# A change to a kernel

A Trainium2 kernel in Tile. Each change is traced through the code before it is run; then its result is given, and at the end why.

## The inputs

From the reference program:

~~~python
D_MODEL = 1024
BATCH = 1
SEQ = 2048
DEPTH = 1
HEAD_DIM = 64
N_Q_HEADS = 8
N_KV_HEADS = 2
Q_PER_KV = N_Q_HEADS // N_KV_HEADS
ATTN_WIDTH = N_Q_HEADS * HEAD_DIM
KV_WIDTH = N_KV_HEADS * HEAD_DIM
WINDOW = 128
ATTN_BLOCK = 128
ROPE_THETA = 10000.0
SSM_HEADS = 8
SSM_HEAD_DIM = 64
SSM_WIDTH = SSM_HEADS * SSM_HEAD_DIM
SSM_GROUPS = 2
HEADS_PER_GROUP = SSM_HEADS // SSM_GROUPS
D_STATE = 128
CONV_WIDTH = 4
CHUNK = 128
CONV_CH = SSM_WIDTH + 2 * SSM_GROUPS * D_STATE
MIX_WIDTH = ATTN_WIDTH + SSM_WIDTH
IN_PROJ = ATTN_WIDTH + 2 * KV_WIDTH + SSM_WIDTH + CONV_CH + SSM_HEADS
D_FF = -(-8 * D_MODEL // (3 * 256)) * 256
N_MOD = 6
EPS = 1e-6
kernel_name = "hymba_swa_sink_ssd_adaln_layer"
~~~

The reference program's inputs, by name, type and shape:

~~~text
x: float32 [1, 2048, 1024]
c: float32 [1, 1024]
positions: int32 [1, 2048]
w_ada: float32 [1, 1024, 6144]
b_ada: float32 [1, 6144]
norm1_w: float32 [1, 1024]
w_in: float32 [1, 1024, 2312]
conv_w: float32 [1, 4, 1024]
conv_b: float32 [1, 1024]
dt_bias: float32 [1, 8]
a_log: float32 [1, 8]
d_skip: float32 [1, 8]
attn_sinks: float32 [1, 8]
ssm_norm_w: float32 [1, 512]
w_out: float32 [1, 1024, 1024]
norm2_w: float32 [1, 1024]
w_gate_up: float32 [1, 1024, 5632]
w_down: float32 [1, 2816, 1024]
final_norm_w: float32 [1024]
~~~

## The kernel

This version passes the check below. Parts that the changes do not touch are left out, as marked.

~~~python
import math
from contextlib import ExitStack
import numpy as np
import concourse.bass as bass
import concourse.tile as tile
from concourse import mybir
from concourse.masks import make_identity
from concourse._compat import with_exitstack
F32 = mybir.dt.float32
F32R = mybir.dt.float32r
I32 = mybir.dt.int32
AF = mybir.ActivationFunctionType
ALU = mybir.AluOpType
P = 128
S = 2048
D = 1024
KT = D // P
T = 512
NB = S // T
NT = T // P
FF = 2816
NF = FF // P
G = 4
# ... lines 24 to 30 stand in the diff
TWO_PI_1 = 6.25
TWO_PI_2 = float((np.float32(2 * math.pi - 6.25).view(np.int32) & np.int32(-4096)).view(np.float32))
# ... lines 33 to 36 left out
def hymba_layer(ctx, tc, xT, crow, pos, wada, vecs, rows, wq, wkv, wz, wx, wo, wgu, wd4, wd2, outT):
    nc = tc.nc
    cst = ctx.enter_context(tc.tile_pool(name="cst", bufs=1))
    wt = ctx.enter_context(tc.tile_pool(name="wt", bufs=1))
    fw = ctx.enter_context(tc.tile_pool(name="fw", bufs=1))
    mixing, projecting = ExitStack(), ExitStack()
    sb = mixing.enter_context(tc.tile_pool(name="mix", bufs=1, side="right"))
    xp = projecting.enter_context(tc.tile_pool(name="mxp", bufs=1))
    ip = projecting.enter_context(tc.tile_pool(name="inp", bufs=1))
    pp = ctx.enter_context(tc.tile_pool(name="pp", bufs=1, space=bass.MemoryType.PSUM))
    dr = ctx.enter_context(tc.tile_pool(name="dr", bufs=1, space=bass.MemoryType.DRAM))
    def big(tag, bufs, dt=F32, pool=sb):
        return pool.tile([P, T], dt, name=tag, tag=tag, bufs=bufs)
    def pair(tag, bufs, dt=F32R, pool=sb):
        two = pool.tile([P, 2, T], dt, name=tag, tag=tag, bufs=bufs)
        return two[:, 0, :], two[:, 1, :]
    def bank(tag, bufs):
        return pp.tile([P, T], F32, name=tag, tag=tag, bufs=bufs)
    def dense():
        return bank("d", 4)
    def side_bank(i):
# ... lines 58 to 63 stand in the diff
        def m1(self):
            return small([P, 2 * P], "m1", self.n1, pool=self.pool)
        def m2(self):
# ... lines 67 to 79 stand in the diff
    nc.sync.dma_start(row, rows.broadcast_to([P, 32]))
    posi = const([P, S // P], "posi", I32, pool=ip)
# ... lines 82 to 86 left out
    ident = const([P, P], "ident", pool=cst)
    make_identity(nc, ident)
    ones = const([P, P], "ones", pool=cst)
# ... lines 90 to 113 left out
    def silu_c(i):
        cs, th = csil[:, i * T:(i + 1) * T], big("s", 3, pool=fw)
        nc.scalar.activation(th, cs, AF.Tanh, scale=0.5)
        nc.vector.scalar_tensor_tensor(cs, th, 1.0, cs, ALU.add, ALU.mult)
    mod = const([P, 48], "mod", pool=cst)
    part = const([P, 48], "part", pool=ip)
    def ada(i, m):
        w = m().rearrange("p h t -> p (h t)").bitcast(F32)
        nc.sync.dma_start(w, wada[i])
        nc.vector.tensor_tensor_reduce(w, w, csil, 0.5, b_ada[:, i:i + 1], ALU.mult, ALU.add, mod[:, i:i + 1])
    def ada_later(i):
        halves = [slice(0, T), slice(T, D)]
# ... lines 126 to 132 stand in the diff
            nc.vector.tensor_tensor_reduce(w, w, csil[:, hs], 0.5, src, ALU.mult, ALU.add, dst)
        yield
    dsh = const([P, 4], "dsh", pool=cst)
    scl1 = const([P, 8], "scl1", pool=ip)
    scl2 = const([P, 8], "scl2", pool=cst)
    sh1, gate1, sh2, gate2 = (mod[:, i * 8:(i + 1) * 8] for i in (0, 2, 3, 5))
    cos = const([P, S // P, HALF], "cos", pool=ip)
    sin = const([P, S // P, HALF], "sin", pool=ip)
    def rope_tables():
        posf = const([P, S // P], "posf", pool=ip)
        nc.vector.tensor_copy(posf, posi)
        ang = big("s", 3, pool=fw)
# ... lines 145 to 151 stand in the diff
            nc.vector.tensor_scalar(k, k, ROUND, turn, ALU.subtract, ALU.subtract)
            nc.vector.scalar_tensor_tensor(r, k, -TWO_PI_1, ang, ALU.mult, ALU.add)
            nc.vector.scalar_tensor_tensor(r, k, -TWO_PI_2, r, ALU.mult, ALU.add)
# ... lines 155 to 160 stand in the diff
        nc.vector.tensor_scalar(a.bitcast(I32), ms.bitcast(I32), 1, None, ALU.logical_shift_right)
        nc.vector.tensor_scalar(y.bitcast(I32), a.bitcast(I32), -1.0, float(0x5F3759DF), ALU.mult, ALU.add)
        if eng is nc.gpsimd:
            eng.tensor_scalar(xh, ms, -0.5, 0.0, ALU.mult, ALU.add)
            for _ in range(3):
                eng.tensor_tensor(a, y, y, ALU.mult)
                eng.tensor_tensor(b, a, xh, ALU.mult)
                eng.tensor_scalar(a, b, 1.0, 1.5, ALU.mult, ALU.add)
                eng.tensor_tensor(y, a, y, ALU.mult)
            return
        for _ in range(3):
# ... lines 172 to 174 left out
    def split(x, into):
        hi, lo = into
        nc.scalar.activation(hi, x, AF.Copy)
        split.last = nc.vector.tensor_tensor(lo, x, hi.bitcast(F32), ALU.subtract)
        return hi, lo
    split_d = {}
    def weight(src, n, key, store):
        two = wt.tile([P, 2, 528], F32R, name="w", tag="w", bufs=SPLIT)
        hi, lo = two[:, 0, :n], two[:, 1, :n]
        if key in split_d:
            nc.sync.dma_start(two[:, :, :n].bitcast(F32), split_d[key])
            return hi, lo
        raw = wt.tile([P, 528], F32, name="raw", tag="raw", bufs=RAW)
        nc.sync.dma_start(raw[:, :n], src)
        nc.scalar.activation(hi, raw[:, :n], AF.Copy)
# ... lines 190 to 197 stand in the diff
        mm3.last = nc.tensor.matmul(out, alo, bhi, start=False, stop=last)
    def square_into(acc, x, first, eng=nc.gpsimd, tmp=tmp):
        if first:
            nc.scalar.activation(acc, x, AF.Square)
        else:
            sq = tmp()[:, 0:x.shape[1]]
            nc.scalar.activation(sq, x, AF.Square)
            eng.tensor_tensor(acc, acc, sq, ALU.add)
    def rstd(acc, eng=nc.vector, st=None):
# ... lines 207 to 212 stand in the diff
        y = small([P, NT], "rstd", 5, pool=cst)[:, 0:n]
        rsqrt(y, ms, n, eng)
        return y
    def spread(y, eng=nc.vector, bc=None):
        dg, n = tmp(), y.shape[1]
        for t in range(n):
            spread.last = eng.tensor_scalar(dg[:, t * P:(t + 1) * P], ident, y[:, t:t + 1], 0.0, ALU.mult, ALU.add)
        bc = (norm_bank() if bc is None else bc)[:, 0:n * P]
        nc.tensor.matmul(bc, ones, dg[:, 0:n * P], start=True, stop=True)
        return bc
    def modulated(x, bc, scale, shift, into):
        h = tmp()
# ... lines 225 to 231 stand in the diff
        load_x.last = nc.sync.dma_start(x, xT[b, d])
        return x
    def halved(two):
        return two[:, 0, :], two[:, 1, :]
# ... lines 236 to 251 stand in the diff
    xs_d = [dr.tile([8, P, T], F32, name=f"xs{b}") for b in range(NB)]
    dt_of = {}
    def staged():
        return small([P, 256], "so", 4, pool=ip)
    def rope(dst, src, heads, gt):
        s4 = src.rearrange("p (h two j) -> p h two j", two=2, j=HALF)
        d4 = dst.rearrange("p (h two j) -> p h two j", two=2, j=HALF)
        tm = big("s", 3, pool=fw)[:, :heads * 64]
        t4 = tm.rearrange("p (h two j) -> p h two j", two=2, j=HALF)
        c = cos[:, gt, :].unsqueeze(1).broadcast_to([P, heads, HALF])
        s = sin[:, gt, :].unsqueeze(1).broadcast_to([P, heads, HALF])
        for i in range(2):
            nc.vector.tensor_tensor(d4[:, :, i, :], s4[:, :, i, :], c, ALU.mult)
# ... lines 265 to 276 stand in the diff
                    ts = slice(t * P, (t + 1) * P)
                    mm3(out, h[k][0][:, ts], h[k][1][:, ts], whi[:, cs], wlo[:, cs],
                        k == 0 and i % per == 0, k == KT - 1 and i % per == per - 1)
            if kp < KT // 2 - 1 and (per == 2 or kp % 2):
                yield
# ... lines 282 to 291 stand in the diff
                        ts = slice(t * P, (t + 1) * P)
                        for c in range(2):
                            cs = slice(e * 256, e * 256 + 256)
                            mm3(qb[t][:, c * 256:c * 256 + 256], h[k][0][:, ts], h[k][1][:, ts],
                                ws[c][0][:, cs], ws[c][1][:, cs], k == 0 and c == 0, k == KT - 1 and c == 1)
                yield
# ... lines 298 to 320 stand in the diff
            ps = dense()
# ... lines 322 to 328 stand in the diff
                    mm3(ps, whi[:, ws], wlo[:, ws], h[k][0], h[k][1], k == 0, k == KT - 1)
            cin = small([P, T + 3], "cin", 2, pool=ip)
            nc.gpsimd.tensor_copy(cin[:, 0:3], halo[:, c, :])
            nc.scalar.copy(cin[:, 3:T + 3], ps)
            nc.gpsimd.tensor_copy(halo[:, c, :], cin[:, T:T + 3])
            cv, th, o = big("s", 3, pool=fw), big("s", 3, pool=fw), big("sx", 2, pool=ip)
            nc.scalar.activation(cv, cin[:, 0:T], AF.Identity, scale=conv_w[:, c, 0:1], bias=conv_b[:, c:c + 1])
            nc.scalar.activation(th, cin[:, 1:1 + T], AF.Copy, scale=conv_w[:, c, 1:2])
            nc.vector.scalar_tensor_tensor(cv, ps, conv_w[:, c, 3:4], cv, ALU.mult, ALU.add)
            nc.vector.scalar_tensor_tensor(th, cin[:, 2:2 + T], conv_w[:, c, 2:3], th, ALU.mult, ALU.add)
# ... lines 339 to 353 stand in the diff
    carry = {"state": None}
    neg_a = const([P, 8], "neg_a")
    k_ring = const([P, 2, 2, 2, P], "k_ring", F32R)
    v_ring = const([P, 4 * 192 + 64], "v_ring", F32R)
    nc.gpsimd.memset(k_ring.bitcast(F32), 0.0)
    nc.gpsimd.memset(v_ring.bitcast(F32), 0.0)
    def steps(b):
        x32 = dt_of[b].rearrange("p t h -> p (t h)")
        scr = tmp()
        u, r, s2, po, av = (scr[:, i * NT * 8:(i + 1) * NT * 8] for i in range(5))
        dt, a = small([P, NT, 8], "dtv", 1), av.rearrange("p (t h) -> p t h", h=8)
        dtf, af = dt.rearrange("p t h -> p (t h)"), a.rearrange("p t h -> p (t h)")
        nc.vector.scalar_tensor_tensor(u, x32, -1.0, x32, ALU.mult, ALU.max)
        nc.scalar.activation(u, u, AF.Exp, scale=-1.0)
        nc.vector.tensor_scalar(r, u, 2.0, None, ALU.add)
        nc.vector.reciprocal(r, r)
        nc.vector.tensor_tensor(u, u, r, ALU.mult)
        nc.vector.tensor_tensor(s2, u, u, ALU.mult)
        nc.vector.tensor_scalar(po, s2, 1.0 / 17, None, ALU.mult)
        for n in (15, 13, 11, 9, 7, 5, 3):
            nc.vector.scalar_tensor_tensor(po, po, 1.0 / n, s2, ALU.add, ALU.mult)
        nc.vector.scalar_tensor_tensor(po, po, 1.0, u, ALU.add, ALU.mult)
        nc.vector.tensor_scalar(u, x32, 0.0, None, ALU.max)
        nc.vector.scalar_tensor_tensor(dtf, po, 2.0, u, ALU.mult, ALU.add)
        nc.vector.tensor_tensor(a, dt, neg_a.unsqueeze(1).broadcast_to([P, NT, 8]), ALU.mult)
        ahi = small([P, NT, 8], "ahi", 1, F32R)
        alo = small([P, NT, 8], "alo", 1)
        nc.vector.tensor_copy(ahi, a)
        nc.vector.tensor_tensor(alo, a, ahi.bitcast(F32), ALU.subtract)
        yield
        ps = bank("st", 1)
        nc.tensor.matmul(ps[:, 0:32], upper, af, start=True, stop=True)
        nc.tensor.matmul(ps[:, 32:64], later, af, start=True, stop=True)
        nc.tensor.matmul(ps[:, 64:96], ones, af, start=True, stop=True)
        ex = small([P, 3, NT, 8], "ex", 1)
        nc.scalar.activation(ex.rearrange("p k t h -> p (k t h)"), ps[:, 0:96], AF.Exp)
        return dt, ahi, alo, ex
# ... lines 391 to 394 left out
    def attentions(b, m):
        late = []
        def values_of(sms, slots, t):
            got = {}
            def turn(j):
                if j % 2 == 0:
                    got["pT"] = [m.m4().rearrange("p h t -> p (h t)").rearrange("p (b j k) -> p b j k", b=4, j=2)
                                 for _ in range(2)]
                transposed(sms[j], got["pT"], len(slots), j % 2)
            def sums(half):
                if half == 0:
# ... lines 406 to 420 stand in the diff
            nc.tensor.transpose(ps[:, 0:P], kv[:, 0:P], ident)
            for r in range(2):
                rs = slice(r * 64, (r + 1) * 64)
                nc.scalar.copy(k_ring[rs, 0, slot, r, :], ps[rs, 0:P])
                nc.vector.tensor_tensor(k_ring[rs, 1, slot, r, :], ps[rs, 0:P],
                                        k_ring[rs, 0, slot, r, :].bitcast(F32), ALU.subtract)
            ps = bank("at", 1)
# ... lines 428 to 432 left out
            nc.vector.scalar_tensor_tensor(qlo, ps, 0.125, qhi.bitcast(F32), ALU.mult, ALU.subtract)
            st = small([P, 4, 8], "ast", 1)
            yield
            sms = []
            for j in range(4):
                if held:
                    held[0](j)
# ... lines 440 to 445 stand in the diff
                    if j == 1:
                        yield
            load_values(kv, slot)
            if held:
                yield
            held = values_of(sms, slots, t)
        for j in range(4):
            held[0](j)
# ... lines 454 to 469 left out
        for i, slot in enumerate(slots):
# ... lines 471 to 493 left out
    def transposed(sm, pT, ns, at):
        ps = bank("at", 1)
# ... lines 496 to 498 left out
        ps = ps[:, :2 * P * ns].rearrange("p (b k) -> p b k", k=P)
        hi, lo = (pT[i][:, 0:2 * ns, at, :] for i in range(2))
        nc.scalar.activation(hi, ps, AF.Copy)
        nc.vector.tensor_tensor(lo, ps, hi.bitcast(F32), ALU.subtract)
    def values(out, pT, slots, half):
        po = bank("am", 1)[:, 0:2 * P]
        for s, slot in enumerate(slots):
            for r in range(2):
                b = 2 * s + r
                vhi, vlo = (v_ring[:, at:at + P] for at in (slot * 192 + r * 64, (2 + slot) * 192 + r * 64))
# ... lines 509 to 516 stand in the diff
            hs, u = slice(4 * g, 4 * g + 4), m.m4()
            uhi, ulo = u[:, 0, :], u[:, 1, :]
# ... lines 519 to 523 left out
        def decays(u, cbt):
            sg = bank("sm", 1)
            nc.tensor.matmul(sg, later_r, u[0], start=True, stop=False)
            nc.tensor.matmul(sg, later_r, u[1], start=False, stop=True)
            dm = m.m2()
# ... lines 529 to 532 left out
        def turned(y, o, ts):
            ps = bank("st", 1)
            for c in range(4):
                nc.tensor.transpose(ps[:, c * P:(c + 1) * P], y[:, c * P:(c + 1) * P], ident)
# ... lines 537 to 548 stand in the diff
            ps = bank("st", 1)
            for c in range(4):
                nc.tensor.transpose(ps[:, c * P:(c + 1) * P], x[c], ident)
            xdt, xsd, xdte = m.m2(), m.m2(), m.m2()
# ... lines 553 to 555 left out
            ps = bank("sm", 1)
# ... lines 557 to 575 left out
            if old is not None:
                y = m.m2()
                yo = bank("st", 1)
# ... lines 579 to 581 left out
                nc.vector.tensor_tensor(by_head(y), by_head(yo), bc64(ecs), ALU.mult)
                nc.gpsimd.tensor_tensor(y, y, xsd, ALU.add)
# ... lines 584 to 589 stand in the diff
                                 xdte[:, g * 256:(g + 1) * 256], start=True, stop=True)
            new = big("state", 2)
            if old is not None:
                nc.gpsimd.tensor_tensor(by_head(new), by_head(old), bc64(etot), ALU.mult)
                nc.vector.tensor_tensor(new, new, st, ALU.add)
            else:
                nc.vector.tensor_copy(new, st)
            carry["state"] = new
            yield
            yd = bank("sm", 1)
# ... lines 600 to 605 left out
            o = m.m2()
            for g in range(2):
# ... lines 608 to 613 stand in the diff
                gs = slice(g * 256, (g + 1) * 256)
                nc.scalar.activation(y[:, gs], y[:, gs], AF.Copy, scale=rs[:, g:g + 1])
            out = (y, o, ts)
            yield
# ... lines 618 to 655 stand in the diff
        flip[0] += 1
        eng = nc.vector if flip[0] % 2 else nc.gpsimd
        eng.tensor_tensor(lo, x, hi.bitcast(F32), ALU.subtract)
    def halves(x, eng):
        two = wt.tile([P, 2, 528], F32R, name="w", tag="w", bufs=SPLIT)
        hi, lo = two[:, 0, 0:T], two[:, 1, 0:T]
        nc.scalar.activation(hi, x, AF.Copy)
        eng.tensor_tensor(lo, x, hi.bitcast(F32), ALU.subtract)
# ... lines 664 to 668 left out
    def operands(s, ops, bp, bc):
# ... lines 670 to 672 left out
        for k in range(4):
# ... lines 674 to 682 left out
            for name, i, j in (("b11", 0, 0), ("b21", 1, 0), ("b22", 1, 1)):
                hi, lo = ops[name][k]
                nc.scalar.activation(hi, h[i, j], AF.Identity, bias=sh[i])
                nc.vector.scalar_tensor_tensor(lo, h[i, j], sh[i], hi.bitcast(F32), ALU.add, ALU.subtract)
            def keep(name, x):
                hi, lo = ops[name][k]
# ... lines 689 to 756 left out
    def down(b, dn, x_pool):
# ... lines 758 to 762 left out
        for g in range(6):
            n = G if g < 5 else NF - 5 * G
            act = []
            for i in range(n):
                a = tmp()
                nc.sync.dma_start(a, act_d[b // 2][g * G + i, b % 2])
                hi, lo = pair("a", 8, pool=dn)
# ... lines 770 to 772 left out
            def columns(c, ts, w, at, sq=None):
                ps = dense()[:, ts]
                for i in range(n):
                    wc = slice(at + i * P, at + (i + 1) * P)
                    hi, lo = act[i]
# ... lines 778 to 782 left out
            if g < 5:
                for c in range(KT):
                    if g == 0:
                        residual()
                    columns(c, slice(0, T), halves(load_w(wd4[g, c]), nc.gpsimd if c % 2 else nc.vector), 0)
                    if g == 0 and c in (0, 2):
                        norm_of_block_before(b)
                    yield
# ... lines 791 to 797 stand in the diff
                    bc = spread(y, bc=side_bank(3))
                    for d in range(KT):
                        x, o = x2[d][:, ts], tmp()[:, ts]
                        nc.vector.scalar_tensor_tensor(o, x, fw_[:, d:d + 1], bc, ALU.mult, ALU.mult)
                        (nc.scalar if b == NB - 1 and d % 2 else nc.sync).dma_start(outT[b, d][:, ts], o)
                    yield
                for part in range(parts):
                    ts = slice(part * T // parts, (part + 1) * T // parts)
# ... lines 806 to 808 left out
                    if parts > 1:
                        drain(final(ts))
                    else:
                        finish_of[b] = final(ts)
    def norm_of_block_before(b):
        if b - 1 in finish_of:
            with tc.issue_after(mm3.last.ins):
                next(finish_of[b - 1], None)
    def drain(side):
# ... lines 818 to 853 stand in the diff
    def rest_of_ada():
        for i in (*range(16, 24), *range(32, 40), *range(24, 32), *range(40, 48)):
            yield from ada_later(i)
            if i == 39:
                nc.vector.scalar_tensor_tensor(scl2, mod[:, 32:40], 1.0, n2w, ALU.add, ALU.mult)
# ... lines 859 to 873 stand in the diff
            while sides and next(sides[0], sides) is sides:
                sides.pop(0)
    def beside(main, ratio):
        for i, _ in enumerate(main):
            yield i
            tick(ratio)
    def run(main, ratio):
        drain(beside(main, ratio))
    def finish(last):
        while last in sides:
            if next(sides[0], sides) is sides:
                sides.pop(0)
    def both(*gens):
        live = list(gens)
        while live:
            for g in list(live):
                if next(g, g) is g:
# ... lines 891 to 962 stand in the diff
            yield from quad(s, f, ops, banks(f))
    with tc.tile_pool(name="b0", bufs=1, reuse_waits="tile") as bp:
        ops = {}
        drain(operands(0, ops, bp, bcs))
        drain(beside(quads(0, ops, lambda f: [dense() for _ in range(4)]), RATIO_UP))
        finish(sides[-1] if sides else None)
    mixing.close()
# ... lines 970 to 976 stand in the diff
            if not sides:
                break
    with tc.tile_pool(name="b1", bufs=1, reuse_waits="tile") as bp:
        ops = {}
        sides.append(operands(1, ops, bp, [spread(y_of[2 + j], bc=side_bank(j)) for j in range(2)]))
        last = sides[-1]
        drain(beside(rest, 0.25))
        finish(last)
        for i, _ in enumerate(quads(1, ops, lambda f: [side_bank(i) if f % 2 else dense() for i in range(4)])):
            if i in (0, 2):
                norm_of_block_before(2)
    drain(down(2, dn, dn))
    x3 = ctx.enter_context(tc.tile_pool(name="x3", bufs=1, reuse_waits="tile"))
    drain(down(3, dn, x3))
_OUTS = [((1, S, D), "float32")]
def _layout(x, c, positions, w_ada, b_ada, norm1_w, w_in, conv_w, conv_b, dt_bias, a_log, d_skip, attn_sinks,
# ... lines 993 to 1015 left out
    wo = w_out[0]
# ... lines 1017 to 1030 left out
def kernel(**inputs):
# ... lines 1032 to 1037 left out
    got = r.results[0]["out_0_dram"]
    return np.ascontiguousarray(got.transpose(0, 3, 1, 2)).reshape(1, S, D)
~~~

## The check

Each version is built for the chip and then run in the instruction-level simulator with its race detector on. The run must end, and the outputs must be finite and agree with the reference within bounds. A version can fail by a data race, a semaphore race, a deadlock, NaN or inf, wrong values, a read of memory that it has not written, or a refusal by the build. The simulator fills memory that was never written with NaN and refuses most reads of bytes that still belong to an earlier tile. Tile gives a tile its slot at its first write; tiles of one tag take their slots in the order in which the code first writes them, while other ready work may be reordered; a deadlock over slots is found when the kernel is built.

## Change 1, to the kernel above

~~~diff
--- before.py
+++ after.py
@@ -24,7 +24,7 @@
 EPS = 1e-6
 NEG = -1e30
 RAW, SPLIT = 5, 6
-TMP, M1, M2, M4 = 9, 3, 8, 4
+TMP, M1, M2, M4 = 8, 3, 8, 4
 MIX, RATIO_UP = 1.1, 0.6
 HALF = 32
 ROPE_THETA = 10000.0
@@ -58,6 +58,8 @@
         return bank(("am", "at", "sm", "st")[i], 1)
     def tmp():
         return big("t", TMP, pool=fw)
+    def sums():
+        return big("acc", 1, pool=fw)
     class tiles:
         def __init__(self, pool, n1, n2, n4):
             self.pool, self.n1, self.n2, self.n4 = pool, n1, n2, n4
@@ -67,13 +69,13 @@
             return big("m2", self.n2, pool=self.pool)
         def m4(self):
             return self.pool.tile([P, 2, T], F32R, name="m4", tag="m4", bufs=self.n4)
-    common, extra = tiles(sb, M1, M2, M4), tiles(xp, 3, 10, 4)
+    common, extra = tiles(sb, M1, M2, M4), tiles(xp, 3, 9, 4)
     def norm_bank():
         return dense()
     def small(shape, name, bufs=2, dt=F32, pool=sb):
         return pool.tile(shape, dt, name=name, tag=name, bufs=bufs)
-    def const(shape, name, dt=F32, pool=sb):
-        return pool.tile(shape, dt, name=name, tag=name, bufs=1)
+    def const(shape, name, dt=F32, pool=sb, bufs=1):
+        return pool.tile(shape, dt, name=name, tag=name, bufs=bufs)
     vec = const([P, 116], "vec", pool=cst)
     nc.sync.dma_start(vec, vecs)
     row = const([P, 32], "row")
@@ -126,7 +128,7 @@
         ws = [big("aw", 2, pool=ip) for _ in halves]
         for w, hs in zip(ws, halves):
             nc.sync.dma_start(w, wada[i, :, hs])
-        for _ in range(3):
+        for _ in range(4):
             yield
         m, pt = mod[:, i:i + 1], part[:, i:i + 1]
         for w, hs, src, dst in zip(ws, halves, (b_ada[:, i:i + 1], pt), (pt, m)):
@@ -145,7 +147,7 @@
         ang3 = ang.rearrange("p (t j) -> p t j", j=HALF)
         nc.vector.tensor_tensor(ang3, posf.unsqueeze(2).broadcast_to([P, S // P, HALF]),
                                 invf.unsqueeze(1).broadcast_to([P, S // P, HALF]), ALU.mult)
-        for dst, turn in ((sin, 0.0), (cos, 0.25)):
+        def one(dst, turn):
             k, r = big("s", 3, pool=fw), big("s", 3, pool=fw)
             nc.vector.tensor_scalar(k, ang, 1.0 / (2 * math.pi), turn, ALU.mult, ALU.add)
             nc.vector.tensor_scalar(k, k, ROUND, None, ALU.add)
@@ -155,6 +157,10 @@
             nc.vector.scalar_tensor_tensor(r, k, -TWO_PI_3, r, ALU.mult, ALU.add)
             nc.vector.tensor_scalar(r, r, PI_IN, -PI_IN, ALU.min, ALU.max)
             nc.scalar.activation(dst.rearrange("p t j -> p (t j)"), r, AF.Sin)
+        one(sin, 0.0)
+        yield
+        one(cos, 0.25)
+        yield
     def rsqrt(y, ms, n, eng=nc.vector, tag="rsq", pool=cst):
         scr = small([P, 3, n], tag, 1, pool=pool)
         a, b, xh = (scr[:, i, :] for i in range(3))
@@ -190,8 +196,52 @@
         nc.gpsimd.tensor_tensor(lo, raw[:, :n], hi.bitcast(F32), ALU.subtract)
         if store:
             split_d[key] = dr.tile([P, 2, n], F32, name="w_" + "_".join(str(k) for k in key))
-            nc.sync.dma_start(split_d[key], two[:, :, :n].bitcast(F32))
+            put(split_d[key], two[:, :, :n].bitcast(F32), 3)
         return hi, lo
+    pending, mixer_phase = [], [True]
+    def put(dst, src, ticks):
+        if mixer_phase[0]:
+            pending.append([ticks, lambda: nc.sync.dma_start(dst, src)])
+        else:
+            nc.sync.dma_start(dst, src)
+    def plan():
+        def query(b):
+            for i in range(8):
+                c, kp = (i % 2, i // 2) if b == 0 else (i // 4, i % 4)
+                yield wq[c][kp], 512, (f"q{c}", kp), b == 1
+        def key_value(b):
+            for i in range(8):
+                yield wkv[i % 4], 528, ("kv", i % 4), b == 1 and i > 3
+        def conv_gate(b):
+            for c in range(8):
+                for half in range(2):
+                    yield wx[c, half], T, ("x", c, half), b == 0
+            for i in range(8):
+                yield wz[i // 4][i % 4], 512, (f"z{i // 4}", i % 4), b == 0
+        def output(b):
+            for c in range(8):
+                for half in range(2):
+                    yield wo[c, half], T, ("o", c, half), b == 0
+        for b in range(3):
+            yield from query(b)
+            yield from key_value(b)
+            yield from conv_gate(b)
+        yield from output(0)
+        yield from query(3)
+        yield from key_value(3)
+        yield from output(1)
+        yield from conv_gate(3)
+    planned, ahead = plan(), []
+    def fetch(n):
+        for _ in range(n):
+            spec = next(planned, None)
+            if spec is not None:
+                ahead.append(weight(*spec))
+    def take_w(n=1):
+        fetch(n - len(ahead))
+        got = [ahead.pop(0) for _ in range(n)]
+        fetch(SPLIT - n - len(ahead))
+        return got
     def mm3(out, ahi, alo, bhi, blo, first, last):
         nc.tensor.matmul(out, ahi, bhi, start=first, stop=False)
         nc.tensor.matmul(out, ahi, blo, start=False, stop=False)
@@ -207,6 +257,8 @@
         st, n = norm_bank() if st is None else st, acc.shape[1] // P
         for t in range(n):
             nc.tensor.matmul(st[:, 2 * t:2 * t + 2], acc[:, t * P:(t + 1) * P], ones[:, 0:2], start=True, stop=True)
+        return root_of(st, n, eng)
+    def root_of(st, n, eng=nc.vector):
         ms = small([P, NT], "ms", 1, pool=cst)[:, 0:n]
         nc.vector.tensor_scalar(ms, st[:, 0:2 * n].rearrange("p (t k) -> p t k", k=2)[:, :, 0], 1.0 / D, EPS,
                                 ALU.mult, ALU.add)
@@ -225,7 +277,7 @@
         nc.vector.scalar_tensor_tensor(h, x, scale, bc, ALU.mult, ALU.mult)
         hi, lo = into
         nc.scalar.activation(hi, h, AF.Identity, bias=shift)
-        nc.vector.scalar_tensor_tensor(lo, h, shift, hi.bitcast(F32), ALU.add, ALU.subtract)
+        modulated.last = nc.vector.scalar_tensor_tensor(lo, h, shift, hi.bitcast(F32), ALU.add, ALU.subtract)
         return hi, lo
     def load_x(b, d):
         x = tmp()
@@ -236,16 +288,28 @@
     def operand():
         return pair("hl", 12, pool=ip)
     def norm1(b, h):
-        acc = tmp()
+        acc, xs = sums(), []
         for d in range(KT):
-            square_into(acc, load_x(b, d), d == 0)
-        yield
+            xs.append(load_x(b, d))
+            yield
+            if d:
+                square_into(acc, xs[d - 1], d == 1)
+        square_into(acc, xs[-1], False)
+        for _ in range(3):
+            yield
         y = rstd(acc)
-        yield
-        bc = spread(y)
+        for _ in range(4):
+            yield
+        bc, ps = const([P, T], "bc", pool=ip, bufs=1), spread(y)
+        nc.scalar.copy(bc, ps)
+        xs = [load_x(b, 0), load_x(b, 1)]
+        yield
+        yield
         for d in range(KT):
-            h.append(modulated(load_x(b, d), bc, scl1[:, d:d + 1], sh1[:, d:d + 1], operand()))
-        yield
+            if d + 2 < KT:
+                xs.append(load_x(b, d + 2))
+            h.append(modulated(xs[d], bc, scl1[:, d:d + 1], sh1[:, d:d + 1], operand()))
+            yield
     q_d = [dr.tile([P, T], F32, name=f"q{t}") for t in range(S // P)]
     z_d = [dr.tile([P, T], F32, name=f"z{t}") for t in range(S // P)]
     kv_d = [dr.tile([P, 2 * P], F32, name=f"kv{t}") for t in range(S // P)]
@@ -265,12 +329,12 @@
             nc.vector.tensor_tensor(t4[:, :, i, :], s4[:, :, 1 - i, :], s, ALU.mult)
         for i, op in ((0, ALU.subtract), (1, ALU.add)):
             nc.gpsimd.tensor_tensor(d4[:, :, i, :], d4[:, :, i, :], t4[:, :, i, :], op)
-    def tokens(b, h, name, srcs, n, toks):
+    def tokens(h, n, toks):
         per = 2 if n == 256 else 1
         banks = [dense() for _ in range(len(toks) // per)]
         plan = [(i, t, banks[i // per][:, i % per * n:i % per * n + n]) for i, t in enumerate(toks)]
         for kp in range(KT // 2):
-            whi, wlo = weight(srcs[kp], 2 * n, (name, kp), b == (0 if name[0] == "z" else 1) and toks[-1] == NT - 1)
+            (whi, wlo), = take_w()
             for e in range(2):
                 k, cs = 2 * kp + e, slice(e * n, (e + 1) * n)
                 for i, t, out in plan:
@@ -282,10 +346,9 @@
         return [(t, out) for _, t, out in plan]
     def queries(b, h):
         if b == 0:
-            qb = [dense() for _ in range(NT)]
+            qb = [side_bank(2), side_bank(3), dense(), dense()]
             for kp in range(KT // 2):
-                ws = first_ws[kp] if kp < len(first_ws) else [weight(wq[c][kp], 512, (f"q{c}", kp), False)
-                                                              for c in range(2)]
+                ws = take_w(2)
                 for e in range(2):
                     k = 2 * kp + e
                     for t in range(NT):
@@ -298,23 +361,23 @@
             for t, ps in enumerate(qb):
                 q = extra.m2()
                 rope(q, ps, 8, t)
-                nc.sync.dma_start(q_d[t], q)
+                put(q_d[t], q, 1)
             return
         for part in range(2):
-            for t, ps in (yield from tokens(b, h, f"q{part}", wq[part], 256, range(NT))):
+            for t, ps in (yield from tokens(h, 256, range(NT))):
                 q = staged()
                 rope(q, ps, 4, b * NT + t)
-                nc.sync.dma_start(q_d[b * NT + t][:, part * 256:part * 256 + 256], q)
+                put(q_d[b * NT + t][:, part * 256:part * 256 + 256], q, 1)
             yield
     def keys_values(b, h):
         dt_of[b] = small([P, NT, 8], "dt", 3)
         for half in range(2):
-            for t, ps in (yield from tokens(b, h, "kv", wkv, 264, (2 * half, 2 * half + 1))):
+            for t, ps in (yield from tokens(h, 264, (2 * half, 2 * half + 1))):
                 kv = staged()
                 rope(kv[:, 0:P], ps[:, 0:P], 2, b * NT + t)
                 nc.scalar.copy(kv[:, P:2 * P], ps[:, P:2 * P])
                 nc.vector.tensor_tensor(dt_of[b][:, t, :], ps[:, 2 * P:2 * P + 8], dt_bias, ALU.add)
-                nc.sync.dma_start(kv_d[b * NT + t], kv)
+                put(kv_d[b * NT + t], kv, 1)
             yield
     def convolved(b, h):
         for c in range(8):
@@ -322,7 +385,7 @@
             for half in range(2):
                 if half:
                     yield
-                whi, wlo = weight(wx[c, half], T, ("x", c, half), b == 0)
+                (whi, wlo), = take_w()
                 for i in range(4):
                     k = 4 * half + i
                     ws = slice(i * P, (i + 1) * P)
@@ -339,15 +402,15 @@
             nc.gpsimd.tensor_tensor(cv, cv, th, ALU.add)
             nc.scalar.activation(th, cv, AF.Tanh)
             nc.vector.scalar_tensor_tensor(o, th, 1.0, cv, ALU.add, ALU.mult)
-            nc.sync.dma_start(xs_d[b][c], o)
+            put(xs_d[b][c], o, 2)
             yield
     def gated(b, h):
         for part in range(2):
-            for t, ps in (yield from tokens(b, h, f"z{part}", wz[part], 256, range(NT))):
+            for t, ps in (yield from tokens(h, 256, range(NT))):
                 z, th = staged(), big("s", 3, pool=fw)[:, 0:256]
                 nc.scalar.activation(th, ps, AF.Tanh, scale=0.5)
                 nc.vector.scalar_tensor_tensor(z, th, 1.0, ps, ALU.add, ALU.mult)
-                nc.sync.dma_start(z_d[b * NT + t][:, part * 256:part * 256 + 256], z)
+                put(z_d[b * NT + t][:, part * 256:part * 256 + 256], z, 1)
             yield
     spill = [dr.tile([8, P, T], F32, name=f"mix{b}") for b in range(NB)]
     mid = [dr.tile([8, P, T], F32, name=f"mid{b}") for b in range(NB)]
@@ -406,15 +469,19 @@
                     got["out"] = m.m2()
                 values(got["out"], got["pT"], slots, half)
                 if half:
-                    nc.sync.dma_start(spill[b][0:4, :, t * P:(t + 1) * P].rearrange("c p t -> p c t"),
-                                      got["out"].rearrange("p (c t) -> p c t", c=4))
+                    put(spill[b][0:4, :, t * P:(t + 1) * P].rearrange("c p t -> p c t"),
+                        got["out"].rearrange("p (c t) -> p c t", c=4), 2)
             return turn, sums
-        held = None
+        def load(t):
+            q, kv = m.m2(), m.m1()
+            nc.sync.dma_start(kv, kv_d[b * NT + t])
+            nc.sync.dma_start(q, q_d[b * NT + t])
+            return q, kv
+        held, nxt = None, load(0)
+        yield
+        yield
         for t in range(NT):
-            gt = b * NT + t
-            q, kv = m.m2(), m.m1()
-            nc.sync.dma_start(kv, kv_d[gt])
-            nc.sync.dma_start(q, q_d[gt])
+            gt, (q, kv) = b * NT + t, nxt
             slot = gt % 2
             slots = [slot] if gt == 0 else [1 - slot, slot]
             ps = bank("am", 1)
@@ -440,6 +507,8 @@
                 sms.append(scores(m, st, qhi, qlo, slots, j))
                 if j == 3:
                     probabilities(st, sms, slots)
+                if j == 2 and t + 1 < NT:
+                    nxt = load(t + 1)
                 yield
                 if held and j % 2:
                     held[1](j // 2)
@@ -509,8 +578,22 @@
                 phi, plo = (pT[i][:, b].rearrange("p j q -> p (j q)") for i in range(2))
                 mm3(po, vhi, vlo, phi, plo, b == 0, b == 2 * len(slots) - 1)
         nc.scalar.copy(out[:, half * 2 * P:(half + 1) * 2 * P], po)
-    def ssds(b, stepping, m):
+    def ssds(b, m):
+        def load_xs(t):
+            xl = m.m4().bitcast(F32).rearrange("p h t -> p (h t)").rearrange("p (c t) -> p c t", c=8)
+            nc.sync.dma_start(xl, xs_d[b][:, :, t * P:(t + 1) * P].rearrange("c p t -> p c t"))
+            return xl
+        def load_z(t):
+            z = m.m2()
+            nc.sync.dma_start(z, z_d[b * NT + t])
+            return z
+        stepping = steps(b)
+        next(stepping)
+        next_xs, next_z = load_xs(0), load_z(0)
+        yield
+        yield
         dt, ahi, alo, ex = yield from stepping
+        yield
         ub = upper.unsqueeze(1).broadcast_to([P, 4, P])
         dst, out = spill[b], None
         def factors(t, g):
@@ -537,12 +620,10 @@
             o3 = o.rearrange("p (c t) -> p c t", c=4)
             for c in range(4):
                 nc.scalar.activation(o3[:, c, :], ps[:, c * P:(c + 1) * P], AF.Copy, scale=snw[:, c:c + 1])
-            nc.sync.dma_start(dst[4:8, :, ts].rearrange("c p t -> p c t"), o3)
+            put(dst[4:8, :, ts].rearrange("c p t -> p c t"), o3, 2)
         for t in range(NT):
             ts = slice(t * P, (t + 1) * P)
-            xl, z = m.m4().bitcast(F32).rearrange("p h t -> p (h t)").rearrange("p (c t) -> p c t", c=8), m.m2()
-            nc.sync.dma_start(xl, xs_d[b][:, :, ts].rearrange("c p t -> p c t"))
-            nc.sync.dma_start(z, z_d[b * NT + t])
+            xl, z = next_xs, next_z
             x = [xl[:, c, :] for c in range(8)]
             ecs, edte, etot = (ex[:, i, t, :] for i in range(3))
             u = factors(t, 0)
@@ -584,6 +665,8 @@
             else:
                 y = xsd
             yield
+            if t + 1 < NT:
+                next_xs = load_xs(t + 1)
             st = bank("st", 1)
             for g in range(2):
                 nc.tensor.matmul(st[:, g * 256:(g + 1) * 256], btok[:, g * P:(g + 1) * P],
@@ -608,6 +691,8 @@
                 nc.scalar.activation(o[:, g * 256:(g + 1) * 256], y[:, g * 256:(g + 1) * 256], AF.Square,
                                      accum_out=ss[:, g:g + 1])
             nc.vector.tensor_scalar(ss, ss, 1.0 / 256, EPS, ALU.mult, ALU.add)
+            if t + 1 < NT:
+                next_z = load_z(t + 1)
             rs = small([P, 2], "rs", 2)
             rsqrt(rs, ss, 2, nc.gpsimd, "rss", sb)
             for g in range(2):
@@ -618,38 +703,37 @@
         yield
         turned(*out)
         yield
-    def out_proj(b, y_of, into, bank_of, norm=None):
-        mix = []
+    def mixed(b, c, into):
+        m = tmp()
+        nc.sync.dma_start(m, spill[b][c])
+        return split(m, into)
+    def out_proj(b, y_of, mix, bank_of, weights, norm):
+        acc = sums()
         for c in range(KT):
-            m = tmp()
-            nc.sync.dma_start(m, spill[b][c])
-            mix.append(split(m, into(c)))
-            if c % 4 == 3:
-                yield
-        acc = tmp()
-        for c in range(KT):
-            ps = bank_of(c)
+            ps, x = bank_of(c), tmp()
+            nc.sync.dma_start(x, xT[b, c])
             for half in range(2):
                 if half:
                     yield
-                whi, wlo = weight(wo[c, half], T, ("o", c, half), b == 0)
+                whi, wlo = weights(c, half)
                 for i in range(4):
                     k = 4 * half + i
                     ws = slice(i * P, (i + 1) * P)
                     mm3(ps, whi[:, ws], wlo[:, ws], mix[k][0], mix[k][1], k == 0, k == KT - 1)
-            x = tmp()
-            nc.sync.dma_start(x, xT[b, c])
             nc.vector.scalar_tensor_tensor(x, ps, gate1[:, c:c + 1], x, ALU.mult, ALU.add)
-            nc.sync.dma_start(mid[b][c], x)
+            put(mid[b][c], x, 1)
             square_into(acc, x, c == 0)
             yield
-        def root():
-            y_of[b] = rstd(acc, st=norm and norm())
-        if norm is None:
-            pending.append([4, root])
-        else:
-            root()
-        yield
+        norm(lambda bank: y_of.__setitem__(b, rstd(acc, st=bank)))
+    def out_proj_later(b, y_of, pool):
+        mix = []
+        for c in range(KT):
+            mix.append(mixed(b, c, pair("mo", 8, pool=pool)))
+            if c % 4 == 3:
+                yield
+        yield from out_proj(b, y_of, mix, lambda c: side_bank(c % 2),
+                            lambda c, half: weight(wo[c, half], T, ("o", c, half), False),
+                            lambda root: root(side_bank(2)))
     act_d = [dr.tile([NF, 2, P, T], F32, name=f"act{s}") for s in range(2)]
     flip = [0]
     def lower(lo, x, hi):
@@ -791,7 +875,7 @@
             else:
                 ws = [halves(load_w(wd2[c]), nc.gpsimd if c % 2 else nc.vector) for c in range(4)]
                 parts = 2 if b == NB - 1 else 1
-                acc = tmp()
+                acc = sums()
                 def final(ts):
                     y = rstd(acc[:, ts], st=side_bank(2))
                     yield
@@ -818,36 +902,42 @@
         for _ in side:
             pass
     def first_norm():
-        accs, h, x0, ws = [tmp(), tmp()], [], [], []
+        accs, h, x0, tables = [tmp(), tmp()], [], [], rope_tables()
+        next(tables)
+        for i in range(2):
+            silu_c(i)
         for d in range(KT):
             x = extra.m2()
             x0.append(x)
-            last_load = nc.sync.dma_start(x, xT[0, d])
-        for d in range(2):
-            ada(8 + d, common.m4)
-            ada(d, extra.m4)
+            nc.sync.dma_start(x, xT[0, d])
         for d in range(KT):
             square_into(accs[d % 2], x0[d], d < 2, nc.vector)
         acc = accs[0]
         nc.vector.tensor_tensor(acc, acc, accs[1], ALU.add)
         st = side_bank(0)
-        y = rstd(acc, st=st)
+        for t in range(NT):
+            nc.tensor.matmul(st[:, 2 * t:2 * t + 2], acc[:, t * P:(t + 1) * P], ones[:, 0:2], start=True, stop=True)
+        next(tables)
+        ada(8, common.m4)
+        ada(0, extra.m4)
+        fetch(2)
+        y = root_of(st, NT)
         bc = spread(y, bc=side_bank(1))
+        ada(9, common.m4)
         for d in range(KT):
             nc.vector.scalar_tensor_tensor(scl1[:, d:d + 1], mod[:, 8 + d:9 + d], 1.0, n1w[:, d:d + 1],
                                            ALU.add, ALU.mult)
             h.append(modulated(x0[d], bc, scl1[:, d:d + 1], sh1[:, d:d + 1], operand()))
+            if d + 1 < KT:
+                ada(1 + d, extra.m4)
             if d + 2 < KT:
                 ada(10 + d, common.m4)
-                ada(2 + d, extra.m4)
-            if d % 2 == 0 and d < 6:
-                ws.append([weight(wq[c][d // 2], 512, (f"q{c}", d // 2), False) for c in range(2)])
-        return h, last_load, ws
+            if d in (1, 3):
+                fetch(2)
+        return h
     with tc.manual_schedule(engines={mybir.EngineType.PE, mybir.EngineType.DVE, mybir.EngineType.SP}):
-        for i in range(2):
-            silu_c(i)
-        h, last_load, first_ws = first_norm()
-        rope_tables()
+        h = first_norm()
+        first_done = mm3.last = modulated.last
     nc.scalar.activation(neg_a, a_log, AF.Exp)
     nc.vector.tensor_scalar(neg_a, neg_a, -1.0, None, ALU.mult)
     nc.vector.tensor_scalar(vec[:, 72:112], vec[:, 72:112], 0.5, None, ALU.mult)
@@ -859,15 +949,16 @@
             if i == 31:
                 nc.vector.tensor_tensor(dsh, sh2[:, 4:8], sh2[:, 0:4], ALU.subtract)
         nc.vector.tensor_scalar(gate2, gate2, 0.5, None, ALU.mult)
-    y_of, sides, due, pending, ada_rest = {}, [], [0.0], [], []
+    y_of, sides, due, background = {}, [], [0.0], []
     def tick(ratio):
         for entry in list(pending):
             entry[0] -= 1
             if entry[0] == 0:
                 pending.remove(entry)
                 entry[1]()
-        if ada_rest:
-            next(ada_rest[0], None)
+        for g in list(background):
+            if next(g, g) is g:
+                background.remove(g)
         due[0] += ratio
         while due[0] >= 1.0:
             due[0] -= 1.0
@@ -891,72 +982,66 @@
                     live.remove(g)
                 else:
                     yield
-    stepping = {}
-    def prepared(b):
-        stepping[b] = steps(b)
-        next(stepping[b])
-    def norm_ahead(b, at):
+    def norm_ahead(b):
         h = []
-        g = norm1(b, h)
-        next(g)
-        pending.extend([[n, lambda: next(g)] for n in at])
+        background.append(norm1(b, h))
         return h
-    def take(g, n):
-        for _ in range(n):
-            next(g)
-    with tc.manual_schedule(engines={mybir.EngineType.PE}):
-        run(queries(0, h), 0)
-        with tc.issue_after(last_load.ins):
-            nxt = norm_ahead(1, (17, 21))
-        rest = rest_of_ada()
-        ada_rest.append(rest)
-        run(keys_values(0, h), 0)
-        prepared(0)
+    def loads(b, mix, turns, into):
+        for cs in turns:
+            for c in cs:
+                mix.append(mixed(b, c, into(c)))
+            yield
+    def out_now(b, mix):
+        yield from out_proj(b, y_of, mix, lambda c: dense(), lambda c, half: take_w()[0],
+                            lambda root: pending.append([4, lambda: root(dense())]))
+    with tc.manual_schedule(engines={mybir.EngineType.PE, mybir.EngineType.SP}):
+        with tc.issue_after(first_done.ins):
+            run(queries(0, h), 0)
+            nxt = norm_ahead(1)
+            background.append(rest_of_ada())
+            run(keys_values(0, h), 0)
         att = attentions(0, common)
         sides.append(att)
         run(convolved(0, h), 0.5)
         run(gated(0, h), 0.5)
-        sides[:] = [both(att, ssds(0, stepping[0], extra))]
+        sides[:] = [both(att, ssds(0, extra))]
         mix0 = sides[0]
-        h = nxt
-        nxt = norm_ahead(2, (16, 22))
+        h, nxt = nxt, norm_ahead(2)
         run(queries(1, h), MIX)
         run(keys_values(1, h), MIX)
-        prepared(1)
         run(convolved(1, h), MIX)
         run(gated(1, h), MIX)
-        mix1 = both(attentions(1, common), ssds(1, stepping[1], extra))
+        mix1 = both(attentions(1, common), ssds(1, extra))
         sides.append(mix1)
         h = nxt
         run(queries(2, h), MIX)
         run(keys_values(2, h), MIX)
-        prepared(2)
-        nxt = norm_ahead(3, (16, 22))
+        nxt = norm_ahead(3)
         run(convolved(2, h), MIX)
         finish(mix0)
-        out = out_proj(0, y_of, lambda c: operand(), lambda c: dense())
-        g = gated(2, h)
-        take(g, 4)
-        for _ in range(4):
-            tick(MIX)
-        take(out, 2)
-        run(g, MIX)
-        run(out, MIX)
+        mix = []
+        background.append(loads(0, mix, [[0], [1], [2], [3], [], [4, 5], [6, 7]], lambda c: operand()))
+        run(gated(2, h), MIX)
+        run(out_now(0, mix), MIX)
         h = nxt
-        run(queries(3, h), MIX)
-        out = out_proj(1, y_of, lambda c: operand() if c % 2 else halved(extra.m4()), lambda c: dense())
         finish(mix1)
-        sides.append(attentions(2, common))
-        take(out, 2)
+        mix, att = [], attentions(2, common)
+        background.append(loads(1, mix, [[], [0], [1], [2], [3], [4], [5], [6], [7]],
+                                lambda c: operand() if c % 2 else halved(extra.m4())))
+        run(queries(3, h), 0)
+        sides.append(att)
         run(keys_values(3, h), 0.5)
-        prepared(3)
-        run(out, 0.5)
+        run(out_now(1, mix), 0.5)
         run(convolved(3, h), 0.5)
         bcs = [spread(y_of[b], bc=side_bank(2 + b)) for b in range(2)]
         run(gated(3, h), 0.5)
-        drain(rest)
-        finish(sides[0] if sides else None)
-    sides.extend([attentions(3, common), ssds(2, stepping[2], common), ssds(3, stepping[3], common)])
+        while background or pending:
+            tick(0)
+        finish(att)
+        while pending:
+            tick(0)
+    mixer_phase[0] = False
+    sides.extend([attentions(3, common), ssds(2, common), ssds(3, common)])
     projecting.close()
     def quads(s, ops, banks):
         for f in range(NF):
@@ -970,7 +1055,7 @@
     dn = ctx.enter_context(tc.tile_pool(name="dn", bufs=1, side="right", reuse_waits="tile"))
     with tc.tile_pool(name="op", bufs=1, reuse_waits="tile") as op:
         for b in (2, 3):
-            sides.append(out_proj(b, y_of, lambda c: pair("mo", 8, pool=op), lambda c: side_bank(c % 2), lambda: side_bank(2)))
+            sides.append(out_proj_later(b, y_of, op))
         drain(beside(down(0, dn, dn), 0.36))
         rest = down(1, dn, dn)
         for _ in beside(rest, 0.8):
~~~

### Trace

1. Hunks in order.
- `TMP` 9 to 8; new tag "acc" (1 slot, `fw`); `extra` m2 10 to 9; `const` gains `bufs`.
- `ada_later` yields 4 times; `rope_tables` becomes a generator; tag "s", 3 slots.
- `weight` stores `split_d[key]` through `put`; new `put`, `plan`, `fetch`, `take_w`; tags "w" (6), "raw" (5).
- `root_of` is split off; `norm1` is spread over ticks, with SBUF `bc`.
- `tokens`, `queries`, `keys_values`, `convolved`, `gated` use `take_w`; stores to `q_d`, `kv_d`, `xs_d`, `z_d` are deferred; `qb` uses "sm", "st" and two "d".
- `attentions` and `ssds` prefetch; stores to `spill` and `mid` are deferred.
- `out_proj` is split; `first_norm` and the main schedule are rewritten; SP becomes manual.

2. Does `plan` match consumption? `queries(0)` takes pairs (c0,c1) per kp, as `(i % 2, i // 2)` gives. Other blocks take 2 parts × 4 kp, `(i // 4, i % 4)`. `kv` has 8 takes, conv 16, z 8, out 16. The tail of the schedule runs `gated(2)`, `out_now(0)`, `queries(3)`, `keys_values(3)`, `out_now(1)`, `convolved(3)`, `gated(3)`, which is the order of `plan`. The orders agree.

3. Is a `split_d` read traced before its store? `weight` registers the key at once and the store fires 3 ticks later. The nearest reuse is `kv`: stored at b=1 for i>3, reread at b=2, 32 takes or more later. Without the `i > 3` guard, i=4 would find the key of i=0. The guard closes this.

4. Is a "w" slot exceeded? `take_w` holds n tiles and fills `ahead` to `SPLIT - n`: 6 live. The next fetch takes the slot of the tile just consumed. That slot is released only after all accessors of the tile, its deferred store included.

5. Can a reload from `split_d` stand on SP ahead of the store that frees its slot? A reload writes the "w" tile directly with `nc.sync.dma_start(two[:, :, :n].bitcast(F32), split_d[key])`. In `tokens` with per=2 a yield follows every kp: kp 0..2 inside, kp 3 in the caller. So each tile is taken about 5 ticks after its fetch, and its store was traced at 3. With `kv` (per=1) the inner yield comes only at kp=1, so 4 takes pass per 2 ticks. A tile fetched at take j has its slot refilled at take j+6, 3 ticks later.
- The stored `kv` tiles of b=1 (i=4..7) are fetched at the last q take (i=4) and kv takes 0,1,2 (i=5,6,7). Their slots are refilled at kv takes 5,6,7 and conv take 0, by x weights that are reloads.
- Ticks: T0 after the last q take, T1 after kv1, T2 after kv3, T3 after kv5, T4 after kv7.
- i=4 is put before T0 and stored at T2, before take 5.
- i=5 is put at kv0 and counts T1, T2, T3; the refill at kv6 comes after T3.
- i=6 is put at kv1 and stored at T3; the refill is at kv7.
- i=7 is put at kv2 and counts T2, T3, T4; the refill is at conv take 0, after T4.
Every store precedes its refill, with no margin left.

6. `queries(0)` takes 2 per tick. The x weights fetched during `keys_values(0)` have store set; their slots are refilled by raw-path tiles, which ACT writes. The x tile fetched at kv2 (plan index 16 = take 10 + 5 + 1 counts from zero: take index j fetches j+5, so index 16 is fetched at take 11, kv3) is refilled at take 17, four ticks on. The store is earlier.

7. Are stage stores traced before their loads? `kv_d` for t=2,3 is put at the last step of `keys_values(0)` and fires in that tick. `attentions(0)` begins with `load(0)` afterwards. `z_d` puts have 1 tick and fire at the closing yield of `gated`; `ssds(0)` starts later. `xs_d[b][7]` fires 2 ticks into `gated`. `tick` handles `pending` before the sides, which closes these.

8. Is `spill[0]` written before `mixed` reads it? `finish(mix0)` does not tick, so puts made inside it stay pending at 2. `loads(0)` reads c=0 on the first tick of `gated(2)`, when such an entry has only dropped to 1. This matters if the attention store for t=3 was put during `finish`.
- mix0 gets MIX ticks: block 1 has 8+4+16+8 = 36 ticks, block 2 up to the end of conv has 28, so about 70 steps. Each `both` round yields twice, one step per generator.
- `att` has already made about 12 steps (24 ticks × 0.5). A tile costs up to 7 yields: 1, 4, 1 at j=1, 1 if held. The total is 34, so 22 remain, needing about 44 steps of 70. It probably ends before `finish`.
- The `ssds` channels 4..7 are read after the `[]` turn, on ticks 6 and 7, past the 2-tick delay.
The yield counts in lines 454 to 493 are left out.

9. `spill[1]`: mix1 starts only after mix0, so part of it runs inside `finish(mix1)`, and its puts made there stay pending with no tick. `loads(1)` opens with `[]`: tick 1 reads nothing; tick 2 fires the stores first and then reads c=0. The trace order of DRAM is sound.

10. Do the source tiles survive that long `finish(mix1)`? Between `finish(mix0)` and `finish(mix1)` there are 8 (`gated`) + 16 (`out_now`) ticks × 1.1, about 26 steps: 13 for each generator. Attention(1) needs 34 and has made about 10 before `finish(mix0)`, so some 11 steps run without a tick. Two `got["out"]` tiles of `common` m2 (8 slots) await untraced stores. At least q and out are m2 per tile; whether `scores` also takes m2 is left out. With 2 of 8 slots pinned, 6 remain, and Tile allocates from a free pool. For `ssds`, `extra` m2 has 9 slots; up to 2 `o` tiles are pinned, while a chunk needs z, next z, xdt, xsd, xdte, dm, y, o. `next_z` is loaded late, after the x tiles have died. Late in t=3 the pinned `o` of t=2 is 1 (`turned` lags one chunk), plus y of t=2, z, xdt, xsd, xdte, one or two `dm`, y: 8 or 9 against 9. A PE or SP instruction in fixed order that needs such a slot would wait on a store placed behind `load_xs`/`load_z` on SP. At t=3 no further loads follow, so the stores can issue once earlier loads pass. The lifetimes depend on left-out lines.

11. Slots elsewhere: `norm1` holds 3 "t" tiles plus `h`, of 8. "acc" has one slot: `norm1(3)` frees it before `out_now(0)`; the root of block 0 fires 4 ticks later, and `out_now(1)` starts 12 ticks later. In the tail, `down(0)` and `out_proj_later` share the slot, and whether PE order is fixed there is settled by the `with` having ended. "s" holds ang, k, r: 3; `silu_c` takes a slot after sin, and the cos pair waits for releases already traced. Space: −2 +2 ("acc") +2 (`bc`) −2 = 0 KiB.

12. No race is found; Tile orders all traced accesses. The riskiest new access is the read of `spill[1]`, closed by the leading `[]` turn, and that of `spill[0]`, closed only by the step count. The open risk is a slot deadlock in m2 during `finish(mix1)`, possible but not proven by the printed lines. The margins in steps 5 and 9 hold exactly, so a pass is expected, with deadlock the chief alternative.

Verdict before the run: it passes the check (chance of passing: 60 in 100).

### Result

The version deadlocked.

~~~text
DeadlockException: Deadlock detected!
Tile cin_7851 (needed by I-7852, InstTensorCopy from kernel.py::394) is waiting for a slot of tag 'cin' (without tag= or offset=, a tile's tag is its name) of pool 'inp' (bufs=2); all of that tag's slots are held by cin_7678, cin_7749.
Tile hl_5643 (needed by I-5646, InstActivation from kernel.py::183) is waiting for a slot of tag 'hl' (without tag= or offset=, a tile's tag is its name) of pool 'inp' (bufs=12); all of that tag's slots are held by hl_5247, hl_5295, hl_5300, hl_5344, hl_5349, hl_5434, hl_5439, hl_5490, hl_5566, hl_5571, hl_5576, hl_5638.
If the tiles on a line above must be live at the same time, raise bufs= for their tag or give some of them another tag.
  line 1121, in kernel: build(nc, arrays)
  line 1114, in build: with tile.TileContext(nc, schedule_with_timeline_sim=True) as tc:
~~~

## Trying a fix

Tag `hl` has 12 slots. Counted from `norm_ahead(3)`, `norm1` makes operand d at tick 18+d; `convolved(2)` takes 16 ticks, so the first comes at tick 2 of `gated(2)`, where the new `loads(0, ...)` also takes `operand()`. The written order matches the twelve held names: six spill operands and six of block 3, the last hl_5638. hl_5643 is the seventh spill operand; I-5646 is `split`'s activation. `out_now(0)` needs all eight, while block 3's serve `queries(3)`, later in fixed PE order. The `cin` line likely follows: later convolution halos were copied early. The repair tried here puts all eight spill operands first and keeps waiting operands few. Holding `norm1(3)` after its SBUF `bc` also releases `acc` before `out_now(0)`; `loads(1)` needs only 8+4.

~~~diff
--- before.py
+++ after.py
@@ -303,4 +303,6 @@
         bc, ps = const([P, T], "bc", pool=ip, bufs=1), spread(y)
         nc.scalar.copy(bc, ps)
+        for _ in range(18 if b == NB - 1 else 0):
+            yield
         xs = [load_x(b, 0), load_x(b, 1)]
         yield
~~~

Operand d of block 3 now comes at tick 36+d: four fill the free slots during `out_now(0)`, the fifth follows its last matmul at tick 40, and the eighth comes at tick 43, before `queries(3)` reads it in its fourth step and before `loads(1)` takes an `hl` slot. No space is added; two "t" tiles wait across `finish(mix1)`. The m2 slots of step 10, hidden until now, remain the main risk. Chance of passing: 64 in 100.

The patched version deadlocked.

~~~text
DeadlockException: Deadlock detected!
Tile x2_15028 (needed by I-15029, InstDMACopy from kernel.py::848) is waiting for a slot of tag 'x2' (without tag= or offset=, a tile's tag is its name) of pool 'dn' (bufs=8); all of that tag's slots are held by x2_13637, x2_13658, x2_13699, x2_13720, x2_13741, x2_14855, x2_14915, x2_14976.
Tile acc_14695 (needed by I-14704, InstActivation from kernel.py::251) is waiting for a slot of tag 'acc' (without tag= or offset=, a tile's tag is its name) of pool 'fw' (bufs=1); all of that tag's slots are held by acc_13762.
Tile t_14835 (needed by I-14836, InstDMACopy from kernel.py::854) is waiting for a slot of tag 't' (without tag= or offset=, a tile's tag is its name) of pool 'fw' (bufs=8); all of that tag's slots are held by t_14713, t_14741, t_14752, t_14782, t_14793, t_14804, t_14808, t_14832.
[cut]
~~~

### A second try, on top of the first

The first fault is gone; no `hl` or `cin` line shows, though the message is cut. A fault that it hid now appears, the slot sharing that step 11 waved through. acc_13762 likely belongs to `out_proj_later(2)`: its third step falls at the end of group 0 of `down(0)`. At ratio 0.36, 40 yields give about 14 of its 18 steps, so it is unfinished when `down(0)` asks for acc_14695 in its last group. Its remaining steps then need t slots behind the squares that wait on acc_14695; the 848 and 854 waits are loads behind that. The changed `acc = sums()` in `down` set it off. Only block 0 needs a second accumulator: at ratio 0.8 block 3's projection ends about 27 yields into `down(1)`, before its last group.

~~~diff
--- before.py
+++ after.py
@@ -878,5 +878,5 @@
                 ws = [halves(load_w(wd2[c]), nc.gpsimd if c % 2 else nc.vector) for c in range(4)]
                 parts = 2 if b == NB - 1 else 1
-                acc = sums()
+                acc = sums() if b else tmp()
                 def final(ts):
                     y = rstd(acc[:, ts], st=side_bank(2))
~~~

In `down(0)` the accumulator takes a t slot, so seven of eight remain beside the projection's own "acc" slot, matching the earlier nine with two accumulators. Later blocks keep "acc", and each is normed before the next one's last group, so eight t slots remain there. No space is added. The projection's `x`, now loaded before its matmuls, holds a t slot longer; that and anything in the cut message are the remaining risks. Chance of passing: 68 in 100.

The patched version passed the check.

The run confirms that both patches together pass; the patched version was not run on a chip. They cure both waits, and the hunk in `down` is not proven alone. Given up are the overlap of block 3's modulation with `gated(2)` and one use of "acc". The "about 27 yields" rests on the yields in lines 806 to 808, which are left out; with none to eight there the count is 24 to 29, still before the last group of `down(1)`. Of "14 of its 18 steps": 18 are the yields, `norm` runs on the nineteenth resume. Calling the 848 wait a load "behind that" guesses at a left-out line.

## Why change 1 failed

The check's rule decides both faults: tiles of one tag are first written in code order, and a full tag waits for a release. The original kernel traced all mix tiles with `take(out, 2)` after tick 20, before block 3's operands at tick 22.

For the second fault, a one-slot tag cannot serve two sums that are open at once when the later one blocks the work that closes the earlier. Before the change both came from `tmp()`, with nine slots.

On a chip. The build stops while the instructions are being ordered, so no program exists and nothing reaches a chip.

The trace in hindsight. No step visited tag "hl". Step 1 did not list it, and step 11, "Slots elsewhere", left the slots of `operand()` uncounted although `norm1` was now spread over ticks. Step 8 walked the turns of `loads(0)` but asked only about `spill[0]`, not about the tiles that `into(c)` allocates.

Setting the 17 yields of `norm1` before its first operand against the 16 ticks of `convolved(2)` would have shown the two generators interleaved.

Step 11 did see `down(0)` and `out_proj_later` share "acc", but let the end of the `with` settle it. Free engine order adds no slot. Multiplying the yields of `down(0)` by 0.36 would have shown both sums open at once.

Steps 10 and 12 named m2 during `finish(mix1)` as the open deadlock risk. The printed messages name no m2 tile. The patched version keeps `finish(mix1)`, the deferred stores and the m2 counts, and it builds. Step 6 opens with "fetched at kv2"; kv3, which it then reaches, is right. Step 7 has `xs_d[b][7]` fire 2 ticks into `gated`; the closing yield of `convolved` spends the first of its 2 ticks, so it fires on tick 1 of `gated`. Step 1 has `ada_later` yield 4 times; with its closing `yield` there are five. Step 3 calls `kv` the nearest reuse; its keys come back after 36 takes, those of `wo` after 32. None of these slips bears on the faults.

To carry over. When a change re-times generators that allocate from one pool tag, or moves their tiles to a smaller tag, list that tag's first writes tick by tick. For each write past the first `bufs`, check that at least one holder can be released without the waiting tile. A release can stand behind that tile through a manually ordered engine or through the slot order of another tag.
